# A change to a kernel

A Trainium2 kernel in Tile. Each change is traced through the code before it is run; then its result is given, and at the end why.

## The inputs

From the reference program:

~~~python
D_MODEL = 1024
BATCH = 1
SEQ = 2048
DEPTH = 1
GRID_W = 64
ATTN_HEADS = 8
HEAD_DIM = 64
ATTN_WIDTH = ATTN_HEADS * HEAD_DIM
WIN_ROWS = 8
WIN_COLS = 16
Q_COLS = 16
BAND_COLS = 2 * WIN_COLS
CONV_WIDTH = D_MODEL - ATTN_WIDTH
CONV_K = 31
IN_WIDTH = 3 * ATTN_WIDTH + 2 * CONV_WIDTH
N_EXPERTS = 16
EC_CAPACITY_FACTOR = 2
EXPERT_FF = 2048
NORM_EPS = 1e-6
kernel_name = "hybrid_natten_conformer_ec_moe_encoder"
_drawn_inputs = setup_inputs
def setup_inputs(seed: int = 0) -> dict:
    key = jax.random.key(seed)
    ks = jax.random.split(key, 20)
    f32 = jnp.float32
    nrm = lambda k, shape, scale: jax.random.normal(k, shape, f32) * scale
    gain = lambda k, shape: 1.0 + 0.02 * jax.random.normal(k, shape, f32)
    return {
        "x": jax.random.normal(ks[0], (BATCH, SEQ, D_MODEL), f32),
        "norm1_g": gain(ks[1], (DEPTH, D_MODEL)),
        "w_in": nrm(ks[2], (DEPTH, D_MODEL, IN_WIDTH), D_MODEL ** -0.5),
        "rpb": nrm(ks[3], (DEPTH, ATTN_HEADS, 2 * WIN_ROWS - 1, 2 * WIN_COLS - 1), 0.02),
        "conv_w": nrm(ks[4], (DEPTH, CONV_K, CONV_WIDTH), CONV_K ** -0.5),
        "conv_b": nrm(ks[5], (DEPTH, CONV_WIDTH), 0.02),
        "conv_ln_g": gain(ks[6], (DEPTH, CONV_WIDTH)),
        "conv_ln_b": nrm(ks[7], (DEPTH, CONV_WIDTH), 0.02),
        "attn_out_g": gain(ks[8], (DEPTH, ATTN_WIDTH)),
        "conv_out_g": gain(ks[9], (DEPTH, CONV_WIDTH)),
        "w_out": nrm(ks[10], (DEPTH, D_MODEL, D_MODEL), (2 * DEPTH * D_MODEL) ** -0.5),
        "norm2_g": gain(ks[11], (DEPTH, D_MODEL)),
        "w_router": nrm(ks[12], (DEPTH, D_MODEL, N_EXPERTS), D_MODEL ** -0.5),
        "w_gate": nrm(ks[13], (DEPTH, N_EXPERTS, D_MODEL, EXPERT_FF), D_MODEL ** -0.5),
        "w_up": nrm(ks[14], (DEPTH, N_EXPERTS, D_MODEL, EXPERT_FF), D_MODEL ** -0.5),
        "w_down": nrm(ks[15], (DEPTH, N_EXPERTS, EXPERT_FF, D_MODEL), (2 * DEPTH * EXPERT_FF) ** -0.5),
        "final_g": gain(ks[16], (D_MODEL,)),
    }
def setup_inputs(seed=0):
    import zlib
    import numpy as np
    out = dict(_drawn_inputs(seed))
    spreads = {}
    factors = {'norm1_g': 2.822,
     'rpb': 5.79,
     'conv_b': 3.305,
     'conv_ln_g': 4.918,
     'conv_ln_b': 5.644,
     'attn_out_g': 5.829,
     'conv_out_g': 5.747,
     'norm2_g': 5.831,
     'final_g': 2.859}
    for name, (base, spread) in spreads.items():
        noise = np.random.default_rng([zlib.crc32(name.encode()), seed]).standard_normal(out[name].shape)
        drawn = base * np.exp(spread * noise) if base else spread * noise
        out[name] = __import__('jax').numpy.asarray(drawn.astype(out[name].dtype))
    for name, factor in factors.items():
        out[name] = (out[name] * factor).astype(out[name].dtype)
    return out
~~~

## The kernel

This version passes the check below.

~~~python
from contextlib import ExitStack
import concourse.bass as bass
import concourse.tile as tile
from concourse import mybir
from concourse.masks import make_identity
from concourse._compat import with_exitstack
F32 = mybir.dt.float32
F32R = mybir.dt.float32r
BF16 = mybir.dt.bfloat16
I32 = mybir.dt.int32
AF = mybir.ActivationFunctionType
ALU = mybir.AluOpType
AX = mybir.AxisListType
P = 128
T = 2048
D = 1024
H = 8
E = 16
FF = 2048
CAP = 256
EPS = 1e-6
NEG = -1.0e30
BIG = 1024.0
EULER = 2.718281828459045
N_SLOTS = 22
NORM_POOL = 2
POOL_LO = 1
LAG = 9
RG = [(0, 0, 12), (1, 4, 16), (1, 12, 16), (2, 20, 12)]
RV_ROWS = [12, 16, 12]
CB = [(0, 0, 24), (1, 8, 32), (1, 24, 32), (2, 40, 24)]
CV_COLS = [24, 32, 24]
CBO = [0, 3, 1, 2]
TB_OFF = [0, 1920, 960]
TB_W = 3200
PV_G1, PV_CW, PV_CB, PV_OG = 0, 8, 132, 136
PV_N = 144
C_ONES, C_TRI, C_IOTA, C_BASE, C_AUX = 0, 128, 256, 512, 528
C_N = 528 + 32
@with_exitstack
def kernel_body(
    ctx: ExitStack,
    tc: tile.TileContext,
    x: bass.AP,
    xT: bass.AP,
    w_in: bass.AP,
    tb: bass.AP,
    pv: bass.AP,
    rows: bass.AP,
    w_router: bass.AP,
    w_out: bass.AP,
    w_gate: bass.AP,
    w_up: bass.AP,
    w_down: bass.AP,
    cst: bass.AP,
    out: bass.AP,
):
    nc = tc.nc
    ctx.enter_context(tc.manual_schedule())
    const = ctx.enter_context(tc.tile_pool(name="const", bufs=1))
    dram = ctx.enter_context(tc.tile_pool(name="dram", bufs=1, space=bass.MemoryType.DRAM))
    psum = ctx.enter_context(tc.tile_pool(name="psum", bufs=8, space=bass.MemoryType.PSUM))
    tiny = ctx.enter_context(tc.tile_pool(name="tiny", bufs=4))
    sm = ctx.enter_context(tc.tile_pool(name="sm", bufs=8))
    big = ctx.enter_context(tc.tile_pool(name="big", bufs=N_SLOTS))
    counter = [0]
    def uid(s):
        counter[0] += 1
        return f"{s}{counter[0]}"
    def slot(shape, dt=F32):
        return big.tile(shape, dt, tag="s", name=uid("s"))
    def e2(shape, dt=F32):
        return sm.tile(shape, dt, tag="e2", name=uid("e"))
    def col(n=1, dt=F32, tag="c"):
        return tiny.tile([P, n], dt, tag=f"{tag}{n}", name=uid("c"))
    def bank(shape, dt=F32):
        return psum.tile(shape, dt, tag="b", name=uid("b"))
    pe = [None]
    def mm(o, l, r, start, stop):
        pe[0] = nc.tensor.matmul(o, l, r, start=start, stop=stop)
    def tr(o, i, idt):
        pe[0] = nc.tensor.transpose(o, i, idt)
    def load(dst, src):
        i = nc.sync.dma_start(dst, src)
        tc.add_manual_dep(
            i.ins, pe[0].ins.name, mybir.DependencyInfo(mybir.DependencyClass.Sync, mybir.DependencyReason.DATA),
            reason="load order",
        )
    def mm3(o, lh, ll, rh, rl, start, stop):
        mm(o, lh, rh, start, False)
        mm(o, lh, rl, False, False)
        mm(o, ll, rh, False, stop)
    def split(hi, lo, src):
        nc.scalar.activation(hi, src, AF.Copy)
        nc.vector.tensor_tensor(lo, src, hi.bitcast(F32), op=ALU.subtract)
    ident = const.tile([P, P], F32, name="ident")
    make_identity(nc, ident)
    pv_sb = const.tile([P, PV_N], F32, tag="pv", name="pv_sb")
    nc.sync.dma_start(pv_sb, pv)
    nhalf = const.tile([P, 8], F32, name="nhalf")
    nc.gpsimd.memset(nhalf, -0.5)
    one = const.tile([P, 1], F32, name="one")
    nc.gpsimd.memset(one, 1.0)
    euler = const.tile([P, E], F32, name="euler")
    nc.gpsimd.memset(euler, EULER)
    def rsqrt_mean(ss, n, k=1, r=None):
        a = col(k)
        nc.vector.tensor_scalar(a, ss, 1.0 / n, EPS, op0=ALU.mult, op1=ALU.add)
        if r is None:
            r = col(k)
        nc.gpsimd.tensor_tensor(out=r, in0=a, in1=nhalf[:, :k], op=ALU.pow)
        return r
    qh_scr = dram.tile([H * 64, T], F32R, name="qh_scr")
    ql_scr = dram.tile([H * 64, T], F32R, name="ql_scr")
    kh_scr = dram.tile([H * 64, T], F32R, name="kh_scr")
    kl_scr = dram.tile([H * 64, T], F32R, name="kl_scr")
    v_scr = dram.tile([H, 4, 64, 8, P], F32R, name="v_scr")
    dw_scr = dram.tile([4, P, 4, 512], F32, name="dw_scr")
    y_scr = dram.tile([4, P, 4, 512], F32, name="y_scr")
    acc = dram.tile([T, D], F32, name="acc")
    h2_scr = dram.tile([T, D], F32, name="h2_scr")
    hT = []
    def load_xT(c):
        ts_ = []
        for dh in range(2):
            t = slot([P, 4, 512])
            nc.sync.dma_start(
                t, xT[dh * 512 : (dh + 1) * 512, c * 512 : (c + 1) * 512].rearrange("(a p) t -> p a t", p=P)
            )
            ts_.append(t)
        return ts_
    def load_x(c):
        ts_ = []
        for hf in range(2):
            t = slot([P, 2, D])
            r0 = c * 512 + hf * 256
            nc.sync.dma_start(t, x[r0 : r0 + 256, :].rearrange("(a p) d -> p a d", p=P))
            ts_.append(t)
        return ts_
    def norm_scale(xs):
        ms = col(4, tag="ms")
        for j in range(4):
            t = xs[j // 2][:, j % 2, :]
            nc.scalar.activation(t, t, AF.Square, accum_out=ms[:, j : j + 1])
        return rsqrt_mean(ms, D, 4)
    def spread(r):
        rb = bank([P, 512])
        for j in range(4):
            tr(rb[:, j * P : (j + 1) * P], r[:, j : j + 1].to_broadcast([P, P]), ident)
        return rb
    def norm_apply(c, xt, rb):
        parts = [(slot([P, 4, 512], F32R), slot([P, 4, 512], F32R)) for _ in xt]
        def rest(k):
            dh, bs = k // 2, slice(2 * (k % 2), 2 * (k % 2) + 2)
            hi, lo = parts[dh]
            eng = nc.gpsimd if k == POOL_LO and c else nc.vector
            eng.tensor_tensor(out=lo[:, bs], in0=xt[dh][:, bs], in1=hi[:, bs].bitcast(F32), op=ALU.subtract)
        for k in range(4):
            dh, b = divmod(k, 2)
            v = xt[dh]
            for a in range(2 * b, 2 * b + 2):
                g = pv_sb[:, PV_G1 + dh * 4 + a : PV_G1 + dh * 4 + a + 1]
                nc.vector.scalar_tensor_tensor(v[:, a, :], v[:, a, :], g, rb, op0=ALU.mult, op1=ALU.mult)
            bs = slice(2 * b, 2 * b + 2)
            nc.scalar.activation(parts[dh][0][:, bs], v[:, bs], AF.Copy)
            if k:
                rest(k - 1)
        rest(3)
        hT.append(parts)
    def load_w(*cols):
        raw = const.tile([P, 8, 256], F32, tag="ab", name=uid("raw"))
        n = 256 // len(cols)
        for s, f0 in enumerate(cols):
            nc.sync.dma_start(
                raw[:, :, s * n : (s + 1) * n], w_in[:, f0 : f0 + n].rearrange("(d p) f -> p d f", p=P)
            )
        return raw
    def split_w(raw, s, eng=None):
        w = slot([P, 2, 8, P], F32R)
        v = raw[:, :, s * P : (s + 1) * P]
        nc.scalar.activation(w[:, 0], v, AF.Copy)
        (eng or nc.gpsimd).tensor_tensor(out=w[:, 1], in0=v, in1=w[:, 0].bitcast(F32), op=ALU.subtract)
        return w
    def proj(ps, w, c, permute=False):
        for d in range(8):
            rh, rl = hT[c][d // 4][0][:, d % 4, :], hT[c][d // 4][1][:, d % 4, :]
            if permute:
                rh = rh.rearrange("p (r b c) -> p b r c", r=8, b=4)
                rl = rl.rearrange("p (r b c) -> p b r c", r=8, b=4)
            mm3(ps, w[:, 0, d, :], w[:, 1, d, :], rh, rl, d == 0, d == 7)
    fill, later = [], []
    now, credit = [0], [0.0]
    def pump(t):
        now[0] += t
        credit[0] += t
        while fill and credit[0] >= fill[0][0]:
            cost, f = fill.pop(0)
            credit[0] -= cost
            f()
        if not fill:
            credit[0] = 0.0
        while later and later[0][0] <= now[0]:
            later.pop(0)[1]()
    def conv_block(i, u):
        a = slot([P, T])
        tap_w = lambda k: pv_sb[:, PV_CW + i * 31 + k : PV_CW + i * 31 + k + 1]
        def first():
            nc.vector.tensor_scalar(
                a, u, tap_w(15), pv_sb[:, PV_CB + i : PV_CB + i + 1], op0=ALU.mult, op1=ALU.add
            )
        def tap(k):
            sh = k - 15
            s, e = max(0, -sh), T - max(0, sh)
            nc.vector.scalar_tensor_tensor(
                a[:, s:e], u[:, s + sh : e + sh], tap_w(k), a[:, s:e], op0=ALU.mult, op1=ALU.add
            )
        def to_tokens(b):
            ps = bank([P, 4, P])
            for j in range(4):
                tr(ps[:, j, :], a[:, (b * 4 + j) * P : (b * 4 + j + 1) * P], ident)
            st = e2([P, 4, P])
            nc.scalar.activation(st, ps, AF.Copy)
            nc.scalar.dma_start(dw_scr[b, :, :, i * P : (i + 1) * P], st)
        def finish():
            for b in range(4):
                later.append((now[0] + LAG + 4 * b, lambda b=b: to_tokens(b)))
        return [(1.3, first)] + [(2.3, lambda k=k: tap(k)) for k in range(31) if k != 15] + [(0, finish)]
    def a_or_g(w, c):
        ps = bank([P, 512])
        proj(ps, w, c)
        return ps
    def gate_a(i, u, wa, wg, c, between=None):
        pg = a_or_g(wg, c)
        sg = e2([P, 512])
        nc.scalar.activation(sg, pg, AF.Sigmoid)
        if between:
            between()
        pa = a_or_g(wa, c)
        nc.vector.tensor_tensor(u[:, c * 512 : (c + 1) * 512], pa, sg, op=ALU.mult)
    def q_part(b, w, c):
        ps = bank([P, 512])
        proj(ps, w, c, permute=True)
        hi, lo = e2([P, 512], F32R), e2([P, 512], F32R)
        nc.scalar.activation(hi, ps, AF.Copy, scale=0.125)
        nc.vector.scalar_tensor_tensor(lo, ps, 0.125, hi.bitcast(F32), op0=ALU.mult, op1=ALU.subtract)
        cs = slice(c * 512, (c + 1) * 512)
        nc.sync.dma_start(qh_scr[b * P : (b + 1) * P, cs].bitcast(F32), hi.bitcast(F32))
        nc.sync.dma_start(ql_scr[b * P : (b + 1) * P, cs].bitcast(F32), lo.bitcast(F32))
    def k_part(b, w, c):
        ps = bank([P, 512])
        proj(ps, w, c)
        hi, lo = e2([P, 512], F32R), e2([P, 512], F32R)
        split(hi, lo, ps)
        cs = slice(c * 512, (c + 1) * 512)
        nc.sync.dma_start(kh_scr[b * P : (b + 1) * P, cs].bitcast(F32), hi.bitcast(F32))
        nc.sync.dma_start(kl_scr[b * P : (b + 1) * P, cs].bitcast(F32), lo.bitcast(F32))
    def v_part(hh, wh, wl, t):
        c, j = divmod(t, 4)
        ps = bank([P, 256])
        for d in range(8):
            lh = hT[c][d // 4][0][:, d % 4, j * P : (j + 1) * P]
            ll = hT[c][d // 4][1][:, d % 4, j * P : (j + 1) * P]
            mm3(ps, lh, ll, wh[:, d, :], wl[:, d, :], d == 0, d == 7)
        st = e2([P, 4, P], F32R)
        parts = st.rearrange("p (a b) (k d) -> p a (b k) d", b=2, k=2)
        split(parts[:, :, 0::3], parts[:, :, 1:3], ps.rearrange("p (a b d) -> p a b d", a=2, b=2))
        r0 = 2 * (t % 2)
        nc.scalar.dma_start(
            v_scr[hh * 4 : (hh + 1) * 4, r0 : r0 + 2, :, t // 2, :].rearrange("h r c d -> (r c) h d").bitcast(F32),
            st.bitcast(F32),
        )
    heads = {}
    tbs, vts = {}, {}
    def load_qk(h):
        qt = slot([P, T], F32R)
        hs = slice(h * 64, (h + 1) * 64)
        for scr, o in ((qh_scr, (h % 2) * 64), (ql_scr, (1 - h % 2) * 64)):
            load(qt[o : o + 64].bitcast(F32), scr[hs].bitcast(F32))
        kh = slot([P, T], F32R)
        load(kh.bitcast(F32), kh_scr[hs].bitcast(F32).unsqueeze(0).to_broadcast([2, 64, T]))
        heads[h] = [qt, kh, None]
    def load_kl(h):
        if h % 2 == 0:
            kl = slot([P, T], F32R)
            load(kl.bitcast(F32), kl_scr[h * 64 : (h + 2) * 64, :].bitcast(F32))
        else:
            kl = heads[h - 1][2]
        heads[h][2] = kl
    def load_v(h, k):
        vt = slot([P, 2, 8, P], F32R)
        for j, cb in enumerate(CBO[2 * k : 2 * k + 2]):
            _, c0, ncol = CB[cb]
            load(vt[: 4 * ncol, j].bitcast(F32), v_scr[h, :, c0 : c0 + ncol].bitcast(F32))
            vts[h, cb] = vt[:, j]
    def load_tb(h, k):
        o, w = ((0, TB_OFF[1]), (TB_OFF[1], TB_W - TB_OFF[1]))[k]
        t = slot([P, w])
        load(t, tb[h, :, o : o + w])
        tbs[h, k] = t
    jobs = [("q", 1), ("a", 1), ("q", 2), ("q", 3), ("a", 2), ("k", 0), ("k", 1), ("a", 3), ("k", 2), ("k", 3), ("v", 0), ("v", 1)]
    ws, raws = {}, {}
    def fetch(n):
        kind, i = jobs[n]
        if kind == "a":
            raws[n] = load_w(2048 + i * P, 1536 + i * P)
        elif kind == "v":
            raws[n] = load_w(1024 + i * 256)
        elif i % 2 == 0:
            raws[n] = raws[n + 1] = load_w(512 * (kind == "k") + i * P)
    def prepare(n):
        kind, i = jobs[n]
        raw = raws.pop(n)
        if kind == "v":
            wh, wl = slot([P, 8, 256], F32R), slot([P, 8, 256], F32R)
            nc.scalar.activation(wh, raw, AF.Copy)
            nc.gpsimd.tensor_tensor(out=wl, in0=raw, in1=wh.bitcast(F32), op=ALU.subtract)
            ws[n] = (wh, wl)
        elif kind == "a":
            ws[n] = [split_w(raw, 0), split_w(raw, 1)]
        else:
            ws[n] = [split_w(raw, i % 2)]
    xs, xts = {}, {}
    xs[0] = load_x(0)
    raw = load_w(2048, 1536)
    xts[0] = load_xT(0)
    r = norm_scale(xs[0])
    rb = spread(r)
    wg, wa = split_w(raw, 0, nc.vector), split_w(raw, 1, nc.vector)
    raw = load_w(0)
    xs[1], xts[1] = load_x(1), load_xT(1)
    norm_apply(0, xts[0], rb)
    xs[2], xts[2] = load_x(2), load_xT(2)
    wq, raws[0] = split_w(raw, 0), raw
    u = slot([P, T])
    for c in range(4):
        if c < 3:
            r = norm_scale(xs[c + 1])
        gate_a(0, u, wa, wg, c)
        if c < 3:
            rb = spread(r)
            norm_apply(c + 1, xts[c + 1], rb)
            if c == 0:
                xs[3], xts[3] = load_x(3), load_xT(3)
        if c == 3:
            prepare(0)
        q_part(0, wq, c)
    fill += conv_block(0, u)
    for n, (kind, i) in enumerate(jobs):
        if n + 1 < len(jobs):
            fetch(n + 1)
        w = ws.pop(n)
        if kind == "a":
            u = slot([P, T])
        for c in range(4):
            if c == 2 and n + 1 < len(jobs):
                prepare(n + 1)
            if kind == "a":
                gate_a(i, u, w[1], w[0], c)
                pump(9.4)
            elif kind == "v":
                if i == 1 and c == 3:
                    break
                for t in range(4):
                    v_part(i, *w, c * 4 + t)
                    pump(2.5)
                if i == 1:
                    if c == 0:
                        load_qk(0)
                        load_kl(0)
                    elif c == 1:
                        load_tb(0, 0)
                        load_tb(0, 1)
                        load_v(0, 0)
            else:
                (q_part if kind == "q" else k_part)(i, w[0], c)
                pump(4.4)
        if kind == "a":
            fill += conv_block(i, u)
    attn = [slot([P, T]) for _ in range(4)]
    ys, ymv, wo = {}, {}, {}
    def conv_load(c):
        ys[c] = slot([P, 4, 512])
        ymv[c] = col(8, tag="mv")
        load(ys[c], dw_scr[c])
    def conv_stats(c, t):
        bst = col(6, tag="bs")
        nc.vector.bn_stats(bst, ys[c][:, t])
        nc.vector.bn_aggr(ymv[c][:, 2 * t : 2 * t + 2], bst)
    def conv_rstd(c):
        ymv[c, "r"] = rsqrt_mean(ymv[c].rearrange("p (r k) -> p r k", k=2)[:, :, 1], 1.0, 4)
    def conv_norm(c, t):
        y = ys[c][:, t]
        nc.vector.tensor_scalar(
            y, y, ymv[c][:, 2 * t : 2 * t + 1], ymv[c, "r"][:, t : t + 1], op0=ALU.subtract, op1=ALU.mult
        )
        nc.gpsimd.tensor_tensor(out=y, in0=y, in1=ln_gb[:, 0], op=ALU.mult)
        nc.gpsimd.tensor_tensor(out=y, in0=y, in1=ln_gb[:, 1], op=ALU.add)
    def conv_store(c):
        nc.gpsimd.dma_start(y_scr[c], ys[c])
    def wo_load(b):
        raw = slot([P, 2, D])
        load(raw, w_out[b * 256 : (b + 1) * 256, :].rearrange("(e p) f -> p e f", p=P))
        wo[b] = [None, None, raw]
    def wo_lead(b, s, k):
        if wo[b][0] is None:
            wo[b][0:2] = slot([P, 2, D], F32R), slot([P, 2, D], F32R)
        hi, lo, raw = (v[:, s, k * 512 : (k + 1) * 512] for v in wo[b])
        nc.gpsimd.tensor_scalar(hi, raw, pv_sb[:, PV_OG + b * 2 + s : PV_OG + b * 2 + s + 1], None, op0=ALU.mult)
    def wo_rest(b, s, k):
        hi, lo, raw = (v[:, s, k * 512 : (k + 1) * 512] for v in wo[b])
        g = pv_sb[:, PV_OG + b * 2 + s : PV_OG + b * 2 + s + 1]
        nc.vector.scalar_tensor_tensor(lo, raw, g, hi.bitcast(F32), op0=ALU.mult, op1=ALU.subtract)
    tiles = [(h, cb, rg) for h in range(H) for cb in CBO for rg in range(4)]
    st_p, st_ps, pts, sums, outs = {}, {}, {}, {}, {}
    def scores(i):
        h, cb, rg = tiles[i]
        cv, c0, ncol = CB[cb]
        rv, r0, nr = RG[rg]
        if rg == 0:
            sums[h, cb] = (col(4, tag="nm"), col(4, tag="rs"))
        bt = tbs[h, cv % 2]
        boff = TB_OFF[cv] % TB_OFF[1] + sum(RV_ROWS[:rv]) * ncol
        n = nr * ncol
        qt, kh, kl = heads[h]
        off = (h % 2) * 64
        qs = slice((rg * 4 + cb) * P, (rg * 4 + cb + 1) * P)
        ps = bank([P, 512])
        khv = kh.rearrange("p (r c) -> p r c", c=64)[:, r0 : r0 + nr, c0 : c0 + ncol]
        klv = kl.rearrange("p (r c) -> p r c", c=64)[off : off + 64, r0 : r0 + nr, c0 : c0 + ncol]
        mm(ps[:, :n], qt[:, qs], khv, True, False)
        mm(ps[:, :n], qt[off : off + 64, qs], klv, False, True)
        nm, rs_ = sums[h, cb]
        s = e2([P, 512])
        nc.vector.tensor_tensor_reduce(
            out=s[:, :n], in0=ps[:, :n], in1=bt[:, boff : boff + n], scale=-1.0, scalar=3.0e38,
            op0=ALU.add, op1=ALU.min, accum_out=nm[:, rg : rg + 1],
        )
        nc.scalar.activation(
            s[:, :n], s[:, :n], AF.Exp, bias=nm[:, rg : rg + 1], scale=-1.0, accum_out=rs_[:, rg : rg + 1]
        )
        st_p[i] = s
    def normed(i):
        h, cb, rg = tiles[i]
        n = RG[rg][2] * CB[cb][2]
        s, rs_ = st_p[i], sums[h, cb][1]
        ri = col(1, tag="ri")
        nc.vector.reciprocal(ri, rs_[:, rg : rg + 1])
        eng = nc.gpsimd if i % NORM_POOL else nc.vector
        eng.tensor_scalar(s[:, :n], s[:, :n], ri, None, op0=ALU.mult)
    def places(v, rg):
        if rg == 0:
            return v[:, 0:5:2].unsqueeze(1)
        if rg == 3:
            return v[:, 11:16:2].unsqueeze(1)
        return v[:, 3 + (rg - 1) * 4 : 9 + (rg - 1) * 4].rearrange("p (a b) q -> p a b q", a=2)[:, :, 0::2]
    def transposes(i):
        h, cb, rg = tiles[i]
        nk = 4 * CB[cb][2]
        nch = RG[rg][2] // 4
        s = st_p.pop(i)
        ps = bank([P, 4, P])
        for c in range(nch):
            tr(ps[:nk, c], s[:, c * nk : (c + 1) * nk], ident)
        if rg == 0:
            pts[h, cb] = (slot([P, 16, P], F32R), slot([P, 16, P], F32R))
        hi, lo = (places(v[:nk], rg) for v in pts[h, cb])
        src = ps[:nk, :nch].rearrange("p (a b) q -> p a b q", b=nch // hi.shape[1])
        nc.scalar.activation(hi, src, AF.Copy)
        st_ps[i] = (hi, lo, src)
    def rests(i):
        hi, lo, src = st_ps.pop(i)
        nc.vector.tensor_tensor(lo, src, hi.bitcast(F32), op=ALU.subtract)
    def values(i):
        h, cb, k = tiles[i]
        nk = 4 * CB[cb][2]
        if k == 0:
            outs[h, cb] = bank([P, 4, P])
        o, vt = outs[h, cb], vts[h, cb]
        for g in ((0, 1, 2), (3, 4), (5, 6), (7,))[k]:
            r0, nr = ((0, 1), (0, 2), (0, 2), (1, 2), (1, 2), (2, 2), (2, 2), (3, 1))[g]
            at = 15 if g == 7 else 2 * g
            for p, part in enumerate(pts[h, cb]):
                nc_mm = nc.tensor.matmul(
                    o[:, r0 : r0 + nr], vt[:nk, g], part[:nk, at : at + nr],
                    start=g == 0 and p == 0, stop=g == 7 and p == 1, skip_group_check=True,
                )
                pe[0] = nc_mm
        if k == 3:
            del pts[h, cb]
            a = (h % 2) * 64
            mine, rest = slice(a, a + 64), slice(64 - a, 128 - a)
            t = e2([P, 4, P])
            nc.scalar.activation(t[mine], o[rest], AF.Copy)
            dst = attn[h // 2][mine].rearrange("p (r b c) -> p r b c", b=4, c=16)[:, :, cb]
            ov, tv = (v[mine].rearrange("p g (r c) -> p (g r) c", c=16) for v in (outs.pop((h, cb)), t))
            nc.vector.tensor_tensor(dst, ov, tv, op=ALU.add)
    gains = const.tile([P, 2 * D], F32, tag="ab", name="gains")
    nc.scalar.dma_start(gains, rows[0:2048].partition_broadcast(P))
    ln_gb, g2 = gains[:, 0:D].rearrange("p (a d) -> p a d", a=2), gains[:, D : 2 * D]
    wr = const.tile([P, 8, E], F32, name="wr")
    nc.scalar.dma_start(wr, w_router.rearrange("p (d e) -> p d e", d=8))
    aff = const.tile([P, 16, E], F32, name="aff")
    ranorm, rcnorm = (const.tile([P, 16], F32, name=n) for n in ("ranorm", "rcnorm"))
    ma, mc, ym, yr, xm, hts, r2s, exs, ara = {}, {}, {}, {}, {}, {}, {}, {}, {}
    def stage_x(t):
        xm[t] = slot([P, 2, D])
        nc.sync.dma_start(xm[t][:, 0], x[t * P : (t + 1) * P, :])
    def stage_y(t):
        ym[t] = e2([P, 512])
        nc.sync.dma_start(ym[t], y_scr[t // 4, :, t % 4])
    def stage_z(t):
        nc.scalar.activation(ym[t], ym[t], AF.Silu)
        junk = e2([P, 512])
        ss = col(2, tag="ys")
        nc.scalar.activation(junk, ym[t], AF.Square, accum_out=ss[:, 0:1])
        yr[t] = rsqrt_mean(ss[:, 0:1], 512, r=rcnorm[:, t : t + 1])
    def stage_a(u):
        ts_ = slice(u * 256, (u + 1) * 256)
        m = slot([P, 2, 4, 256], F32R)
        for b in range(4):
            nc.scalar.activation(m[:, 0, b], attn[b][:, ts_], AF.Copy)
            nc.vector.tensor_tensor(m[:, 1, b], attn[b][:, ts_], m[:, 0, b].bitcast(F32), op=ALU.subtract)
        for t in range(2):
            ma[2 * u + t] = m[:, :, :, t * P : (t + 1) * P]
    def stage_q(t):
        sq = e2([P, 4, P])
        for b in range(4):
            nc.scalar.activation(sq[:, b], attn[b][:, t * P : (t + 1) * P], AF.Square)
        ps = bank([P, 2])
        for b in range(4):
            mm(ps[:, 0:1], sq[:, b], one, b == 0, b == 3)
        ara[t] = rsqrt_mean(ps[:, 0:1], 512, r=ranorm[:, t : t + 1])
    def stage_b(t):
        y = ym.pop(t)
        if t % 2 == 0:
            m = slot([P, 2, 2, 4, P], F32R)
            mc[t], mc[t + 1] = m[:, 0], m[:, 1]
        m = mc[t]
        ps = bank([P, 4, P])
        for j in range(4):
            tr(ps[:, j, :], y[:, j * P : (j + 1) * P], ident)
        split(m[:, 0], m[:, 1], ps)
    def stage_c(t, n, first=0):
        ns = slice(n * 512, (n + 1) * 512)
        for part in range(2):
            ps = bank([P, 512])
            for e in range(4):
                wh, wl = wo[(0 if part else 2) + e // 2][0:2]
                lh, ll = (v[:, k, e] for v in ((ma if part else mc)[t],) for k in range(2))
                mm3(ps, lh, ll, wh[:, e % 2, ns], wl[:, e % 2, ns], e == 0, e == 3)
            if part == 0 and n == 0:
                stage_q(t)
            nc.vector.scalar_tensor_tensor(
                xm[t][:, 0, ns], ps, (ara if part else yr)[t], xm[t][:, 0, ns], op0=ALU.mult, op1=ALU.add
            )
        if n:
            ss = col(2, tag="ss")
            nc.scalar.activation(xm[t][:, 1], xm[t][:, 0], AF.Square, accum_out=ss[:, 0:1])
            r2s[t] = rsqrt_mean(ss[:, 0:1], D)
    def stage_h(t):
        xt = xm[t]
        nc.sync.dma_start(acc[t * P : (t + 1) * P, :], xt[:, 0])
        nc.vector.scalar_tensor_tensor(xt[:, 1], xt[:, 0], r2s.pop(t), g2, op0=ALU.mult, op1=ALU.mult)
        nc.sync.dma_start(h2_scr[t * P : (t + 1) * P, :], xt[:, 1])
    def stage_d(t):
        xt = xm.pop(t)
        if t % 2 == 0:
            hts[t] = slot([P, 2, 8, P])
            hts[t + 1] = hts[t][:, 1]
            hts[t] = hts[t][:, 0]
        ht = hts[t]
        for b in range(2):
            ps = bank([P, 4, P])
            for j in range(4):
                tr(ps[:, j, :], xt[:, 1, (b * 4 + j) * P : (b * 4 + j + 1) * P], ident)
            if b == 0:
                nc.scalar.activation(ht[:, 0:4], ps, AF.Copy)
            else:
                nc.vector.tensor_copy(ht[:, 4:8], ps)
    def stage_r(t):
        ht = hts.pop(t)
        lg = bank([P, E])
        for d in range(8):
            mm(lg, ht[:, d], wr[:, d, :], d == 0, d == 7)
        mx = col()
        nc.vector.tensor_reduce(mx, lg, axis=AX.X, op=ALU.max)
        ex = col(E, tag="ex")
        nc.vector.tensor_scalar(ex, lg, mx, None, op0=ALU.subtract)
        nc.gpsimd.tensor_tensor(out=ex, in0=euler, in1=ex, op=ALU.pow)
        exs[t] = ex
    def stage_s(t):
        ex = exs.pop(t)
        sx = col()
        nc.vector.tensor_reduce(sx, ex, axis=AX.X, op=ALU.add)
        rx = col()
        nc.vector.reciprocal(rx, sx)
        nc.vector.tensor_scalar(aff[:, t, :], ex, rx, None, op0=ALU.mult)
    row0, rk, wins = [], [], {}
    def stage_k(t):
        if t == 0:
            row0.append(slot([P, 16, P]))
            rk.append(bank([P, 16]))
            mm(rk[0], ones16, zero16, True, False)
        a = aff[:, t, 0:1]
        ps = bank([P, P])
        tr(ps, a.to_broadcast([P, P]), ident)
        row = row0[0][:, t]
        nc.scalar.activation(row, ps, AF.Copy)
        w = []
        for k in range((t + 7) // 8):
            n = min(8, t - 8 * k)
            g = e2([P, 8, P], BF16)
            nc.vector.tensor_scalar(
                g[:, :n], row0[0][:, 8 * k : 8 * k + n], a, None, op0=ALU.is_lt, op1=ALU.add,
                accum_out=cnt[:, t, k : k + 1],
            )
            w += [g[:, j] for j in range(n)]
        eq, g = e2([P, P]), e2([P, P], BF16)
        nc.vector.scalar_tensor_tensor(eq, row, a, tri, op0=ALU.is_equal, op1=ALU.mult)
        nc.vector.scalar_tensor_tensor(g, row, a, eq, op0=ALU.is_lt, op1=ALU.add)
        wins[t] = w + [g]
    def stage_l(t):
        for j, g in enumerate(wins.pop(t)):
            mm(rk[0][:, j : j + 1], g, ones16[:, 0:1], False, j == t == 15)
    NT_ = len(tiles)
    LS, LT = 6, 2
    beside = {}
    def on(i, *fs):
        beside.setdefault(i, []).extend(fs)
    for c in range(4):
        o = 12 * c
        on(o, lambda c=c: conv_load(c))
        for t in range(4):
            on(o + 7 + t, lambda c=c, t=t: conv_stats(c, t))
            on(o + 12 + t, lambda c=c, t=t: conv_norm(c, t))
        on(o + 10, lambda c=c: conv_rstd(c))
        on(o + 16, lambda c=c: conv_store(c))
    for b in range(4):
        on((58, 66, 90, 106)[b], lambda b=b: wo_load(b))
        for n in range(4):
            i = (68, 76, 98, 114)[b] + (2 * n if b < 3 else n)
            on(i, lambda b=b, n=n: wo_lead(b, n // 2, n % 2))
            on(i + 2, lambda b=b, n=n: wo_rest(b, n // 2, n % 2))
    on(112, lambda: stage_y(0), lambda: stage_y(1))
    on(119, lambda: stage_x(0))
    on(121, lambda: stage_x(1))
    on(120, lambda: stage_y(2))
    on(124, lambda: stage_z(0))
    on(125, lambda: stage_z(1))
    on(127, lambda: stage_b(0))
    for i in range(-LS, NT_):
        if -4 <= i < 0:
            v_part(1, *w, 16 + i)
            pump(100)
        if 0 <= i + LT < NT_:
            transposes(i + LT)
        j = i + LS
        if j < NT_:
            h, k = divmod(j, 16)
            if k == 3:
                load_v(h, 1)
            if h + 1 < H:
                if k == 3:
                    load_qk(h + 1)
                if k == 5:
                    load_kl(h + 1)
                if k == 8:
                    load_tb(h + 1, 0)
                if k == 13:
                    load_v(h + 1, 0)
            if h and k == 0:
                load_tb(h, 1)
            scores(j)
        if 0 <= j - 1 < NT_:
            normed(j - 1)
        if 0 <= i + LT < NT_:
            rests(i + LT)
        if i >= 0:
            values(i)
        for f in beside.pop(i, []):
            f()
    stage_a(0)
    cs_t = e2([P, 512])
    nc.sync.dma_start(cs_t, cst[:, 0:512])
    small = const.tile([P, 2 * PV_N], BF16, tag="pv", name="small")
    nc.vector.tensor_copy(small[:, 0 : 2 * P], cs_t[:, C_ONES : C_ONES + 2 * P])
    ones16, tri = small[:, 0:P], small[:, P : 2 * P]
    levels = const.tile([P, 15], I32, name="levels")
    nc.vector.tensor_copy(levels, cs_t[:, C_IOTA + 1 : C_IOTA + 16])
    zero16 = small[:, 2 * P : 2 * P + 16]
    nc.vector.memset(zero16, 0.0)
    cnt = const.tile([P, 16, 2], F32, name="cnt")
    nc.vector.memset(cnt, 0.0)
    def gate_parts(ts_, e0, g):
        rest = e2([P, 16, g])[:, ts_]
        av = aff[:, ts_, e0 : e0 + g]
        gv = [aux[:, ts_, e0 : e0 + g, 2 + k] for k in range(3)]
        nc.vector.tensor_copy(gv[0], av)
        nc.vector.tensor_tensor(rest, av, gv[0], op=ALU.subtract)
        nc.vector.tensor_copy(gv[1], rest)
        nc.vector.tensor_tensor(gv[2], rest, gv[1], op=ALU.subtract)
    def route(e0, g, bits):
        thr = const.tile([P, g], I32, name=uid("thr"))
        state = {}
        steps = []
        def begin():
            nc.vector.memset(thr, 0)
        def offer(b, nb):
            k = (1 << nb) - 1
            lv = tiny.tile([P, k], I32, tag=f"lv{e0}", name=uid("lv"), bufs=1)
            nc.vector.tensor_scalar(lv, levels[:, :k], b, None, op0=ALU.logical_shift_left)
            cand = tiny.tile([P, k, g], I32, tag=f"cand{e0}", name=uid("cd"), bufs=1)
            nc.vector.tensor_tensor(
                cand, thr[:, :].unsqueeze(1).to_broadcast([P, k, g]), lv[:, :].unsqueeze(2).to_broadcast([P, k, g]),
                op=ALU.bitwise_or,
            )
            ge = e2([P, k, g, 16], BF16)
            nc.vector.tensor_tensor(
                ge, aff[:, :, e0 : e0 + g].rearrange("p t e -> p e t").unsqueeze(1).to_broadcast([P, k, g, 16]),
                cand.bitcast(F32).unsqueeze(3).to_broadcast([P, k, g, 16]), op=ALU.is_ge,
            )
            red = tiny.tile([P, k, g], BF16, tag=f"red{e0}", name=uid("rd"), bufs=2)
            with nc.allow_low_precision("counts up to 16"):
                nc.vector.tensor_reduce(red, ge, axis=AX.X, op=ALU.add)
            state["red"] = red
        def count(b, nb):
            tot = bank([P, (1 << nb) - 1, g])
            mm(tot, ones16, state["red"], True, True)
            state["tot"] = tot
        def take(b, nb):
            k = (1 << nb) - 1
            kf = tiny.tile([P, k, g], F32, tag=f"kf{e0}", name=uid("kf"), bufs=1)
            nc.vector.tensor_scalar(kf, state["tot"], CAP - 0.5, None, op0=ALU.is_ge)
            keep = tiny.tile([P, g], I32, tag=f"kp{e0}", name=uid("kp"), bufs=1)
            with nc.allow_low_precision("counts up to 15"):
                nc.vector.tensor_reduce(keep, kf.rearrange("p k g -> p g k"), axis=AX.X, op=ALU.add)
            nc.vector.scalar_tensor_tensor(thr, keep, b, thr, op0=ALU.logical_shift_left, op1=ALU.bitwise_or)
        b = 30
        prev = None
        while b:
            nb = min(bits, b)
            b -= nb
            def step(b=b, nb=nb, prev=prev):
                if prev is None:
                    begin()
                else:
                    take(*prev)
                offer(b, nb)
            steps.append((step, lambda b=b, nb=nb: count(b, nb)))
            prev = (b, nb)
        av = aff[:, :, e0 : e0 + g]
        def choose():
            take(*prev)
            sel = e2([P, 2, 17, g], BF16)
            state["sel"] = sel
            for k, op in ((0, ALU.is_gt), (1, ALU.is_equal)):
                nc.vector.tensor_tensor(
                    sel[:, k, 0:16], av, thr.bitcast(F32).unsqueeze(1).to_broadcast([P, 16, g]), op=op,
                )
            nc.vector.memset(sel[:, :, 16], 0.0)
        def before():
            sel = state["sel"]
            pre = bank([P, 2, 17, g])
            mm(pre, tri, sel, True, False)
            for t in range(16):
                mm(
                    pre[:, :, t + 1 : 17], ones16, sel[:, :, t].unsqueeze(2).to_broadcast([P, 2, 16 - t, g]),
                    False, t == 15,
                )
            state["pre"] = pre
        def place():
            sel, pre = state["sel"], state["pre"]
            ngt = tiny.tile([P, g], F32, tag=f"ngt{e0}", name=uid("ng"), bufs=1)
            nc.vector.tensor_copy(ngt, pre[:, 0, 16])
            pg, pe_, ke = e2([P, 16, g]), e2([P, 16, g]), e2([P, 16, g])
            nc.vector.scalar_tensor_tensor(pg, pre[:, 0, 0:16], -BIG, sel[:, 0, 0:16], op0=ALU.add, op1=ALU.mult)
            nc.vector.tensor_tensor(pe_, pre[:, 1, 0:16], ngt[:, :].unsqueeze(1).to_broadcast([P, 16, g]), op=ALU.add)
            nc.vector.scalar_tensor_tensor(ke, pe_, float(CAP), sel[:, 1, 0:16], op0=ALU.is_lt, op1=ALU.mult)
            nc.vector.scalar_tensor_tensor(pe_, pe_, -BIG, ke, op0=ALU.add, op1=ALU.mult)
            nc.vector.scalar_tensor_tensor(slots[:, :, e0 : e0 + g], pg, BIG, pe_, op0=ALU.add, op1=ALU.add)
            gate_parts(slice(0, 16), e0, g)
        return steps + [(choose, before), (place, lambda: None)]
    ids, gates, hot = {}, {}, {}
    def one_hot(e, ts_):
        if e not in hot:
            hot[e] = slot([P, 16, 256], BF16)
        for t in ts_:
            nc.vector.tensor_scalar(hot[e][:, t], iota, slots[:, t, e : e + 1], None, op0=ALU.is_equal)
    def make_list(e):
        oh = hot.pop(e)
        lp = bank([P, 2, 8])
        for hf in range(2):
            for t in range(16):
                mm(lp[:, hf, 0:5], oh[:, t, hf * P : (hf + 1) * P], aux[:, t, e, :], t == 0, t == 15)
        ls = col(12, tag="ls")
        l3 = ls.rearrange("p (h k) -> p h k", h=2)
        nc.vector.tensor_copy(l3[:, :, 0:5], lp[:, :, 0:5])
        idx = [col(1, I32, tag="idx") for _ in range(2)]
        for hf in range(2):
            nc.vector.scalar_tensor_tensor(
                idx[hf], l3[:, hf, 0:1], float(P), l3[:, hf, 1:2], op0=ALU.mult, op1=ALU.add
            )
        gt = col(2, tag="gt")
        nc.vector.tensor_tensor(gt, l3[:, :, 3], l3[:, :, 4], op=ALU.add)
        nc.vector.tensor_tensor(gt, gt, l3[:, :, 2], op=ALU.add)
        ids[e], gates[e] = idx, gt
    xs_raw, xsT = {}, {}
    def gather_rows(dst, src, idx):
        for hf in range(2):
            nc.gpsimd.indirect_dma_start(
                out=dst[:, hf, :], out_offset=None, in_=src,
                in_offset=bass.IndirectOffsetOnAxis(ap=idx[hf][:, :1], axis=0),
            )
    def gather(e):
        xs_raw[e] = slot([P, 2, D])
        gather_rows(xs_raw[e], h2_scr[:, :], ids[e])
    def turn(e, b):
        if b == 0:
            xsT[e] = (slot([P, 8, 256], F32R), slot([P, 8, 256], F32R))
        hi, lo = xsT[e]
        ps = bank([P, 2, 256])
        for hf in range(2):
            for j in range(2):
                d = b * 2 + j
                tr(ps[:, j, hf * P : (hf + 1) * P], xs_raw[e][:, hf, d * P : (d + 1) * P], ident)
        split(hi[:, b * 2 : b * 2 + 2], lo[:, b * 2 : b * 2 + 2], ps)
    raw_w, hl_w = {}, {}
    def load_part(u, part):
        e, k = divmod(u, 8)
        fs = slice(k * 256, (k + 1) * 256)
        if part < 2:
            raw = slot([P, 8, 256])
            load(raw, (w_gate, w_up)[part][e][:, fs].rearrange("(d p) f -> p d f", p=P))
        else:
            raw = slot([P, 2, D])
            load(raw, w_down[e][fs, :].rearrange("(c p) m -> p c m", p=P))
        raw_w[u, part] = raw
    def split_part(u, part, k):
        if k == 0:
            shape = [P, 8, 256] if part < 2 else [P, 2, D]
            hl_w[u, part] = (slot(shape, F32R), slot(shape, F32R))
        split(*(v.rearrange("p a b -> p (a b)")[:, k * 1024 : (k + 1) * 1024] for v in (*hl_w[u, part], raw_w[u, part])))
        if k == 1 and 0 < u < NU - 2:
            load_part(u + 2, part)
    hid = {}
    accs = {}
    def up_chunk(e, j):
        u = e * 8 + j // 2
        xh, xl = xsT[e]
        fs = slice((j % 2) * P, (j % 2 + 1) * P)
        ps = bank([P, 2, 256])
        for i in range(2):
            wh, wl = hl_w[u, i]
            for d in range(8):
                mm3(ps[:, i], wh[:, d, fs], wl[:, d, fs], xh[:, d], xl[:, d], d == 0, d == 7)
        return ps
    def act_chunk(e, j, ps):
        s = e2([P, 256])
        nc.scalar.activation(s, ps[:, 0], AF.Silu)
        nc.vector.tensor_tensor(s, s, ps[:, 1], op=ALU.mult)
        h = e2([P, 2, 256], F32R)
        split(h[:, 0], h[:, 1], s)
        hid[e, j] = h
    def down_chunk(e, j):
        if j == 0:
            accs[e] = [bank([P, 512]) for _ in range(4)]
        h = hid.pop((e, j))
        wh, wl = hl_w[e * 8 + j // 2, 2]
        for m in range(2):
            ms = slice(m * P, (m + 1) * P)
            for n in range(2):
                ns = slice(n * 512, (n + 1) * 512)
                mm3(
                    accs[e][m * 2 + n], h[:, 0, ms], h[:, 1, ms], wh[:, j % 2, ns], wl[:, j % 2, ns],
                    j == 0, j == 15,
                )
    def finish_expert(e):
        eo = slot([P, 2, D])
        for m in range(2):
            for n in range(2):
                dst = eo[:, m, n * 512 : (n + 1) * 512]
                g = gates[e][:, m : m + 1]
                if n == 0:
                    nc.scalar.activation(dst, accs[e][m * 2 + n], AF.Copy, scale=g)
                else:
                    nc.vector.tensor_scalar(dst, accs[e][m * 2 + n], g, None, op0=ALU.mult)
            nc.gpsimd.indirect_dma_start(
                out=acc[:, :], out_offset=bass.IndirectOffsetOnAxis(ap=ids[e][m][:, :1], axis=0),
                in_=eo[:, m, :], in_offset=None, compute_op=ALU.add,
            )
    NU = E * 8
    order = [(p_, k) for p_ in range(3) for k in range(2)]
    for t in range(0, 16):
        if t + 3 < 16:
            stage_y(t + 3)
        if t + 1 < 16:
            stage_b(t + 1)
        if t % 2 == 1 and t < 15:
            stage_a((t + 1) // 2)
        if t >= 1:
            stage_h(t - 1)
        if t + 2 < 16:
            stage_z(t + 2)
        if t >= 2:
            stage_s(t - 2)
        stage_c(t, 0)
        if t >= 1:
            stage_d(t - 1)
        if t + 2 < 16:
            stage_x(t + 2)
        if t >= 2:
            stage_k(t - 2)
        stage_c(t, 1)
        if t >= 1:
            stage_r(t - 1)
        if t >= 2:
            stage_l(t - 2)
        if t >= 11:
            load_part(*((0, 0), (0, 1), (0, 2), (1, 0), (1, 1))[t - 11])
    base = e2([P, 48])
    nc.sync.dma_start(base, cst[:, C_BASE : C_BASE + 48])
    load_part(1, 2)
    stage_h(15)
    tables = const.tile([P, 4 * D], BF16, tag="ab", name="tables")
    iota = tables[:, 0:256]
    aux = tables[:, 256 : 256 + 16 * E * 5].rearrange("p (t e k) -> p t e k", t=16, e=E)
    slots = tables[:, 256 + 16 * E * 5 : 256 + 16 * E * 7].bitcast(F32).rearrange("p (t e) -> p t e", e=E)
    stage_s(14)
    stage_d(15)
    nc.vector.tensor_copy(iota, cs_t[:, C_IOTA : C_IOTA + 256])
    nc.vector.tensor_copy(
        aux[:, :, :, 0:2], base[:, 16:48].rearrange("p (t k) -> p t k", k=2).unsqueeze(2).to_broadcast([P, 16, E, 2]),
    )
    stage_k(14)
    gate_parts(slice(0, 15), 0, 1)
    stage_r(15)
    stage_l(14)
    split_part(0, 0, 0)
    split_part(0, 0, 1)
    stage_s(15)
    stage_k(15)
    stage_l(15)
    c0 = col(16, tag="ct")
    nc.vector.tensor_tensor(c0, cnt[:, :, 0], cnt[:, :, 1], op=ALU.add)
    nc.vector.tensor_tensor(c0, base[:, 0:16], c0, op=ALU.subtract)
    nc.vector.tensor_tensor(slots[:, :, 0], c0, rk[0], op=ALU.add)
    one_hot(0, range(16))
    gate_parts(slice(15, 16), 0, 1)
    make_list(0)
    gather(0)
    for p_, k in order[2:]:
        split_part(0, p_, k)
    for b in range(4):
        turn(0, b)
    for part in range(3):
        load_part(2, part)
    todo, early = {}, {}
    def at(j, f, when=todo):
        when.setdefault(j, []).append(f)
    def steps_at(j, steps):
        for k, (f, g) in enumerate(steps):
            at(j + k, f)
            at(j + k + 1, g, early)
    steps_at(0, route(1, 1, 4))
    steps_at(10, route(2, E - 2, 2))
    fin = {}
    def final_load(t):
        y = slot([P, 2, D])
        nc.sync.dma_start(y[:, 0], acc[t * P : (t + 1) * P, :])
        fin[t] = y
    def final_norm(t):
        y = fin[t]
        ss = col(2, tag="ss")
        nc.scalar.activation(y[:, 1], y[:, 0], AF.Square, accum_out=ss[:, 0:1])
        fin[t, "r"] = rsqrt_mean(ss[:, 0:1], D)
    def final_store(t):
        y = fin.pop(t)
        nc.vector.scalar_tensor_tensor(y[:, 1], y[:, 0], fin.pop((t, "r")), last["fg"], op0=ALU.mult, op1=ALU.mult)
        nc.sync.dma_start(out[t * P : (t + 1) * P, :], y[:, 1])
    last = {}
    def last_begin():
        last["fg"] = slot([P, D])
        nc.sync.dma_start(last["fg"], rows[T : T + D].partition_broadcast(P))
        last["mine"] = slot([P, 2, D])
        gather_rows(last["mine"], acc[:, :], ids[E - 1])
    for e in range(1, E):
        j = (e - 1) * 16 + {1: 9, 2: 10}.get(e, 4)
        at(j, lambda e=e: one_hot(e, range(8)))
        at(j + 1, lambda e=e: one_hot(e, range(8, 16)))
        at(j + 2, lambda e=e: make_list(e))
        at(j + 2, lambda e=e: gather(e))
        for b in range(4):
            at(e * 16 - 2 + b // 2, lambda e=e, b=b: turn(e, b))
    at((E - 1) * 16 + 1, last_begin)
    for t in range(16):
        j = (E - 1) * 16 + 2 + t * 3 // 4
        at(j, lambda t=t: final_load(t))
        at(j + 1, lambda t=t: final_norm(t))
        at(j + 2, lambda t=t: final_store(t))
    for jj in range(E * 16 + 1):
        e, j = divmod(jj, 16)
        u = jj // 2
        ps = up_chunk(e, j) if e < E else None
        for f in early.pop(jj, []):
            f()
        if e < E:
            act_chunk(e, j, ps)
        if jj:
            down_chunk(*divmod(jj - 1, 16))
            if j == 0 and e < E:
                finish_expert(e - 1)
        if e == E:
            break
        for f in todo.pop(jj, []):
            f()
        if u + 1 < NU:
            for p_, k in order[(j % 2) * 3 : (j % 2) * 3 + 3]:
                split_part(u + 1, p_, k)
    e = E - 1
    mine, fg = last["mine"], last["fg"]
    res = slot([P, 2, D])
    for m in range(2):
        ss = col(2, tag="fs")
        for n in range(2):
            ns = slice(n * 512, (n + 1) * 512)
            nc.vector.scalar_tensor_tensor(
                mine[:, m, ns], accs[e][m * 2 + n], gates[e][:, m : m + 1], mine[:, m, ns], op0=ALU.mult, op1=ALU.add
            )
        nc.scalar.activation(res[:, m], mine[:, m], AF.Square, accum_out=ss[:, 0:1])
        r = rsqrt_mean(ss[:, 0:1], D)
        nc.vector.scalar_tensor_tensor(res[:, m], mine[:, m], r, fg, op0=ALU.mult, op1=ALU.mult)
        nc.gpsimd.indirect_dma_start(
            out=out, out_offset=bass.IndirectOffsetOnAxis(ap=ids[e][m][:, :1], axis=0),
            in_=res[:, m, :], in_offset=None,
        )
_ARGS = [
    "x", "xT", "w_in", "tb", "pv", "rows", "w_router", "w_out", "w_gate", "w_up", "w_down", "cst",
]
def _bias_index():
    import numpy as np
    none = 15 * 31
    out = np.full((P, TB_W), none, np.int64)
    qr, qc = np.divmod(np.arange(P), 16)
    for cv, ncol in enumerate(CV_COLS):
        cb, c0 = ((0, 0), (1, 8), (3, 40))[cv]
        off = TB_OFF[cv]
        for rv, nr in enumerate(RV_ROWS):
            rg, r0 = ((0, 0), (1, 4), (3, 20))[rv]
            q_r, q_c = (rg * 8 + qr)[:, None, None], (cb * 16 + qc)[:, None, None]
            k_r, k_c = (r0 + np.arange(nr))[None, :, None], (c0 + np.arange(ncol))[None, None, :]
            rs = np.clip(q_r - 4, 0, 24)
            cs = np.clip(q_c - 8, 0, 48)
            ok = (k_r >= rs) & (k_r < rs + 8) & (k_c >= cs) & (k_c < cs + 16)
            at = (k_r - q_r + 7) * 31 + (k_c - q_c + 15)
            out[:, off : off + nr * ncol] = np.where(ok, at, none).reshape(P, -1)
            off += nr * ncol
    return out
def _constants():
    import numpy as np
    p = np.arange(P)
    cst = np.zeros((P, C_N), np.float32)
    cst[:, C_ONES : C_ONES + P] = 1
    cst[:, C_TRI : C_TRI + P] = p[:, None] < p[None, :]
    cst[:, C_IOTA : C_IOTA + 256] = np.arange(256)
    cst[:, C_BASE : C_BASE + 16] = np.arange(16) * P
    for t in range(16):
        cst[:, C_AUX + 2 * t] = t
        cst[:, C_AUX + 2 * t + 1] = p
    return cst
def _layout(inputs):
    import numpy as np
    a = {k: np.asarray(v) for k, v in inputs.items()}
    x = a["x"][0]
    rpb = np.concatenate([a["rpb"][0].reshape(H, -1), np.full((H, 1), NEG, np.float32)], axis=1)
    by_part = lambda v: v.reshape(-1, P).T
    pv = np.concatenate(
        [
            by_part(a["norm1_g"][0]),
            a["conv_w"][0].reshape(31, 4, P).transpose(2, 1, 0).reshape(P, 124),
            by_part(a["conv_b"][0]),
            by_part(a["attn_out_g"][0]),
            by_part(a["conv_out_g"][0]),
        ],
        axis=1,
    )
    res = {
        "x": x,
        "xT": x.T,
        "w_in": a["w_in"][0],
        "tb": rpb[:, _bias_index()],
        "pv": pv,
        "rows": np.concatenate([a["conv_ln_g"][0], a["conv_ln_b"][0], a["norm2_g"][0], a["final_g"]]),
        "w_router": a["w_router"][0].reshape(8, P, E).transpose(1, 0, 2).reshape(P, 8 * E),
        "w_out": a["w_out"][0],
        "w_gate": a["w_gate"][0],
        "w_up": a["w_up"][0],
        "w_down": a["w_down"][0],
        "cst": _constants(),
    }
    return {k: np.ascontiguousarray(v) for k, v in res.items()}
def kernel(**inputs):
    import concourse.bacc as _bacc
    import concourse.tile as _tile
    from concourse import mybir as _mybir
    from concourse.bass_utils import run_bass_kernel_spmd as _run
    nc = _bacc.Bacc("TRN2", target_bir_lowering=False, num_devices=1)
    laid = _layout(inputs)
    arrays, args = {}, []
    for name in _ARGS:
        v = laid[name]
        arrays[f"in_{name}_dram"] = v
        args.append(nc.dram_tensor(f"in_{name}_dram", v.shape, _mybir.dt.from_np(v.dtype), kind="ExternalInput").ap())
    args.append(nc.dram_tensor("out_0_dram", (T, D), _mybir.dt.float32, kind="ExternalOutput").ap())
    with _tile.TileContext(nc) as tc:
        kernel_body(tc, *args)
    r = _run(nc, [arrays], core_ids=[0])
    return r.results[0]["out_0_dram"].reshape(1, T, D)
~~~

## The check

Each version is built for the chip and then run in the instruction-level simulator with its race detector on. The run must end, and the outputs must be finite and agree with the reference within bounds. A version can fail by a data race, a semaphore race, a deadlock, NaN or inf, wrong values, a read of memory that it has not written, or a refusal by the build. The simulator fills memory that was never written with NaN and refuses most reads of bytes that still belong to an earlier tile. Tile gives a tile its slot at its first write; tiles of one tag take their slots in the order in which the code first writes them, while other ready work may be reordered; a deadlock over slots is found when the kernel is built. The race detector takes semaphore waits and drains, with what follows from them, as order. Queue order serves between TensorE's matmuls and transposes, except in the row-tile case below; on another engine it does not order a compute instruction's write after an earlier compute instruction's read, whatever the distance. It also counts as data races, when nothing orders them, two engines on one PSUM bank and 32-partition quadrant, reads included; two matmuls from different row tiles of one tiling mode into one bank and quadrant; and two Pool instructions in which different Q7 cores both read or both write the same 16 partitions, the cores being counted from each operand's start partition. A wait on an engine's compute instruction covers its earlier compute instructions. Most reads of SBUF or PSUM bytes last written under another tensor's name are refused, padding included.

## Change 1, to the kernel above

~~~diff
--- before.py
+++ after.py
@@ -280,11 +280,8 @@
         load(kh.bitcast(F32), kh_scr[hs].bitcast(F32).unsqueeze(0).to_broadcast([2, 64, T]))
         heads[h] = [qt, kh, None]
     def load_kl(h):
-        if h % 2 == 0:
-            kl = slot([P, T], F32R)
-            load(kl.bitcast(F32), kl_scr[h * 64 : (h + 2) * 64, :].bitcast(F32))
-        else:
-            kl = heads[h - 1][2]
+        kl = slot([P, T], F32R)
+        load(kl.bitcast(F32), kl_scr[h * 64 : (h + 1) * 64].bitcast(F32).unsqueeze(0).to_broadcast([2, 64, T]))
         heads[h][2] = kl
     def load_v(h, k):
         vt = slot([P, 2, 8, P], F32R)
@@ -422,13 +419,12 @@
         boff = TB_OFF[cv] % TB_OFF[1] + sum(RV_ROWS[:rv]) * ncol
         n = nr * ncol
         qt, kh, kl = heads[h]
-        off = (h % 2) * 64
         qs = slice((rg * 4 + cb) * P, (rg * 4 + cb + 1) * P)
         ps = bank([P, 512])
         khv = kh.rearrange("p (r c) -> p r c", c=64)[:, r0 : r0 + nr, c0 : c0 + ncol]
-        klv = kl.rearrange("p (r c) -> p r c", c=64)[off : off + 64, r0 : r0 + nr, c0 : c0 + ncol]
+        klv = kl.rearrange("p (r c) -> p r c", c=64)[:, r0 : r0 + nr, c0 : c0 + ncol]
         mm(ps[:, :n], qt[:, qs], khv, True, False)
-        mm(ps[:, :n], qt[off : off + 64, qs], klv, False, True)
+        mm(ps[:, :n], qt[:, qs], klv, False, True)
         nm, rs_ = sums[h, cb]
         s = e2([P, 512])
         nc.vector.tensor_tensor_reduce(
~~~

### Trace

1. Hunks.
 - `load_kl`: every head now allocates `slot([P, T], F32R)` from tag "s" (22 slots, 8 KiB each) and fills both 64-partition halves with its own 64 rows of `kl_scr`. Before, an odd head reused `heads[h - 1][2]`.
 - `scores`: `off` is gone, `klv` spans 128 partitions, and the second matmul uses all of `qt[:, qs]`.

2. Operands and values. For h=1, `load_qk` puts qh at partitions 64-127 and ql at 0-63. The new second matmul gives qh·kl + ql·kl; the old one gave only qh·kl. The extra term is the product of two residues, so it is tiny and moves the score towards the exact product. Both operands start at partition 0 with K=128, output is at most 512 columns in one bank, and start/stop flags are unchanged. Legal.

3. DRAM reads. `kl_scr[h * 64 : (h + 1) * 64]` has shape [64, 2048], repeated to [2, 64, 2048], the same form as the `kh` load. All 128 partitions are written. `k_part` wrote those rows in the jobs loop. A source may repeat. This closes.

4. Slots: lifetimes. With j=i+6 and k=j%16, qt/kh of h+1 load at k=3, kl at k=5, tb0 at k=8, v0 at k=13. Scores of h read qt, kh and kl until k=15. Before, an even head held one kl tile; now it holds two from k=5. Heads 1, 3 and 5 already held two from k=5. The growth is therefore one slot in the later part of even heads.

5. The added load at j=101, i=95 (`load_kl(7)`). Live: qt/kh of heads 6 and 7 (4), kl6 (1), tb (2), v(5,1), v(6,0), v(6,1) (3), two pts pairs (4), attn[0..2] (3), wo hi/lo of b=0,1 (4), raw2 (1). Total 22, so kl7 is the 23rd. Is this already a cycle? The load sits on SP; `values(95)` on PE needs no new "s" slot and frees a pts pair and v(5,1). Its rests are earlier on VectorE. The load waits, then proceeds.

6. The old code at j=85, i=79 gives a comparison: qt/kh 4, kl4 and kl6 2, tb 2, v 3, pts 4, attn 3, wo hi/lo 4, raw1 1 = 23. That is also a load waiting for values on PE, so a shortage at a DMA does not by itself decide anything. A shortage at a compute instruction has to be sought.

7. Iteration i=98, j=104, k=8. `transposes(100)` and `rests(100)` take a pts pair, `load_tb(7, 0)` replaces tb(6,0), and `wo_lead(2, 0, 0)` first writes hi2. At i=99, `values(99)` finishes its pts pair and then first writes attn[3].

8. Iteration i=100, j=106, at `wo_rest(2, 0, 0)`, the first write of lo2. Live: qt/kh of 6 and 7: 4; kl6 and kl7: 2; tb(6,1), tb(7,0): 2; v(6,0), v(6,1): 2; pts of tiles 100-103: 2; attn: 4; hi/lo of b=0,1: 4; raw2: 1; hi2: 1. Sum 22. lo2 is the 23rd. Without kl7 the sum is 21 and lo2 takes the last slot exactly.

9. What could free a slot here?
 - pts and v(6,0) end at `values(103)`. `values(102)` has g=5, reading places 10 and 11; place 11 is written for rg=3 by `rests(103)`, a VectorE instruction traced at i=101, behind the stalled `wo_rest`. PE cannot pass that matmul to reach `values(103)`.
 - tb(6,1) ends with scores of tile 111, whose `tensor_tensor_reduce` is on VectorE behind it; qt6, kh6 and kl6 end with that tile's matmuls, on PE behind `values(102)`.
 - raw2 is read by `wo_rest` itself until i=106.
 - attn, wo hi/lo, qt7, kh7, kl7, tb(7,0) and v(6,1) live on past this.
 Every release lies behind the stalled VectorE instruction.

10. Can VectorE issue `rests(103)` first? The body enters `tc.manual_schedule()`, which points to code order per engine; its inner working is not printed. ScalarE and VectorE queues are strict FIFO per the Trainium skill's PSUM page, so once in that order the hardware cannot pass it. A scheduler that reordered VectorE work would escape.

11. Remaining places. At head 0, `load_kl(1)` at j=5 is a DMA. Its live set is hT[3] 4, v weights 2, qt/kh 4, kl0 1, tb 2, v 2 and pts 2: 17, plus conv leftovers that the pumps drain. PSUM and e2 tags are untouched.

12. Weighing: arithmetic and reads are sound. The forecast fault is a slot cycle at lo2 of b=2, in head 6, found when the kernel is built. The doubt is only whether VectorE order is free to move.

Verdict before the run: it deadlocks (chance of passing: 14 in 100).

### Result

The version deadlocked.

~~~text
DeadlockException: Deadlock detected!
Tile s994_5865 (needed by I-5911, InstTensorScalarPtr from kernel.py::409) is waiting for a slot of tag 's' of pool 'big' (bufs=22); all of that tag's slots are held by s325_3270, s326_3271, s327_3272, s328_3273, s808_5164, s809_5165, s856_5351, s857_5352, s860_5362, s861_5365, s874_5412, s920_5593, s937_5660, s943_5678, s955_5729, s956_5732, s957_5735, s970_5780, s985_5843, s986_5844, s987_5846, s993_5864.
If the tiles on a line above must be live at the same time, raise bufs= for their tag or give some of them another tag.
  line 1110, in kernel: with _tile.TileContext(nc) as tc:
~~~

## Trying a fix

Steps 8 and 9 found it: s994_5865 is lo2, first written by `wo_rest(2, 0, 0)`, with all 22 slots held, s993_5864 (hi2) among them. Loading kl7 at `k == 5` makes kl6 and kl7 overlap; each kl load must wait until its own head starts.

~~~diff
--- before.py
+++ after.py
@@ -659,6 +659,4 @@
                 if k == 3:
                     load_qk(h + 1)
-                if k == 5:
-                    load_kl(h + 1)
                 if k == 8:
                     load_tb(h + 1, 0)
@@ -666,4 +664,5 @@
                     load_v(h + 1, 0)
             if h and k == 0:
+                load_kl(h)
                 load_tb(h, 1)
             scores(j)
~~~

At i=100 kl7 is absent, so lo2 takes slot 22. The new risk is PE waiting in scores(112) for kl7 behind the hi tile of `transposes(108)`. At i=106, 18 slots are live once scores(111) is done; hi, kl7, tb(7,1) and lo make 22, so none needs a later PE release. Earlier heads hold fewer. One kl is live at a time, never more than before the change, so a second shortage is unlikely. Chance of passing: 91 in 100.

The patched version passed the check.

The run bears out the count: the patched version builds and passes, though it was not run on a chip. The patch cures the fault and keeps the change. It gives up the early kl load, which no longer overlaps the previous head's last scores. "each kl load must wait until its own head starts" is too strong: at i=100 it is enough that kl7 has no slot yet, or that another tile has left. Both hunks were tested only together.

## Why change 1 failed

The message states the rule: a first write waits until its tag has a free slot. The wait can end only if some release does not need an instruction behind it on the same engine. That VectorE keeps code order is inferred from `manual_schedule()` and the failed run. Before the change head 7 reused head 6's kl tile, which left one slot for lo2.

On a chip. The build stops while the instructions are being ordered, so no program exists and nothing reaches a chip.

The trace in hindsight. Steps 8 and 9 decided it and hold: the count of 22 holders with lo2 as the 23rd, then the search for a release.

Recounted and upheld: 22 at i=95 before kl7, 23 in the old code at i=79, 17 at j=5, and place 11 written only for rg=3. Step 10 rested on the unprinted working of `manual_schedule()`; the deadlock shows that VectorE did not issue `rests(103)` ahead of the waiting write. Step 11's "conv leftovers that the pumps drain" was not counted, and the deadlock came later than that point. The patched version, with kl7 first written at i=106, agrees with step 8's count of 21 without kl7.

To carry over. When a change lengthens or adds a tile in a full shared tag under manual scheduling, count the live tiles at each first write that the change can leave without a slot, by a DMA or by a compute instruction. Where none is free, check whether every release needs, directly or through other engines, an instruction behind that write on its own engine. One release that can come while the write waits, and whose slot no earlier first write of the tag takes, lets the write go on.
